# Two-layer trunk: dilated attention, long convolution, gated mixing and SwiGLU feed-forward

A Trainium2 kernel in Tile, and a series of changes to it. Each change is traced through the code, then its result is given.

Each layer runs `mixer` and then `ffn`. Weight pieces are loaded on SP by `prefetch`, split by `hi_of` and `lo_of` into F32R halves, and multiplied on PE with three matmuls per product. Side work (filter generation, convolution, attention) is written as generators that `tick()` advances, at most two at a time, between the projections' matmuls. PE instructions keep the order of the code, while the other engines' ready work may be reordered under the tracked dependencies. Every tag owns a fixed number of slots (8 `ps` banks, 17 `big`, 5 `hi` and 5 `lo`, 8 `t512`), and a tile takes its slot at its first write and gives it back after its last reader.

## The inputs

The reference program's inputs, by name, type and shape:

~~~text
x: float32 [1, 256, 1024]
norm_mix_pre: float32 [2, 1024]
norm_mix_post: float32 [2, 1024]
norm_ffn_pre: float32 [2, 1024]
norm_ffn_post: float32 [2, 1024]
w_in: float32 [2, 1024, 7680]
conv_w: float32 [2, 3, 3072]
conv_b: float32 [2, 3072]
filt_w1: float32 [2, 33, 64]
filt_b1: float32 [2, 64]
filt_freq1: float32 [2, 64]
filt_w2: float32 [2, 64, 64]
filt_b2: float32 [2, 64]
filt_freq2: float32 [2, 64]
filt_w3: float32 [2, 64, 4096]
hyena_bias: float32 [2, 2, 1024]
w_o_attn: float32 [2, 512, 1024]
w_o_hyena: float32 [2, 1024, 1024]
w_gate: float32 [2, 1024, 2048]
b_gate: float32 [2, 2048]
w_out: float32 [2, 1024, 1024]
w_gate_up: float32 [2, 1024, 5632]
w_down: float32 [2, 2816, 1024]
~~~

## The kernel

This version passes the check below.

~~~python
import math
import numpy as np
import concourse.bass as bass
from concourse import mybir
from concourse.masks import make_identity
F32 = mybir.dt.float32
F32R = mybir.dt.float32r
BF16 = mybir.dt.bfloat16
AF = mybir.ActivationFunctionType
OP = mybir.AluOpType
PSUM = bass.MemoryType.PSUM
P = 128
D = 1024
L = 256
DEPTH = 2
KT = D // P
D_FF = 2816
NF = D_FF // P
SCALE = 128 ** -0.5
EPS = 1e-6
MAGIC = 1.5 * 2.0 ** 23
POOL_LO = 5
PC_H, PC_G, PC_OH, PC_OA, PC_OUT, PC_GU, PC_DN = 0, 24, 40, 48, 52, 60, 104
N_PIECES = 126
def trunk(tc, nc, a, out):
    import contextlib
    from collections import deque
    es = contextlib.ExitStack()
    with es:
        es.enter_context(tc.manual_schedule(engines={mybir.EngineType.PE}))
        pool = lambda name, bufs=1, **kw: es.enter_context(tc.tile_pool(name=name, bufs=bufs, **kw))
        cst = pool("cst")
        wp = pool("wp")
        big = pool("big")
        sm = pool("sm")
        ps = pool("ps", space=PSUM)
        def acc():
            return ps.tile([P, 512], F32, tag="ps", bufs=8, name="acc")
        pst = psm = acc
        def bigt(dt=F32, name="big"):
            return big.tile([P, 1024], dt, tag="big", bufs=17, name=name)
        def t512(name):
            return sm.tile([P, 512], F32, tag="t512", bufs=8, name=name)
        def r512(name):
            return sm.tile([P, 512], F32R, tag="r512", bufs=8, name=name)
        def f256(name, dt=F32):
            return sm.tile([P, L], dt, tag="f256", bufs=4, name=name)
        def s1(name):
            return sm.tile([P, 1], F32, tag="s1", bufs=12, name=name)
        def mm(o, lT, r, start, stop):
            nc.tensor.matmul(o, lT, r, start=start, stop=stop)
        def mm3(o, lh, ll, rh, rl, start, stop):
            mm(o, lh, rh, start, False)
            mm(o, lh, rl, False, False)
            mm(o, ll, rh, False, stop)
        def hi_of(o, i):
            nc.scalar.activation(o, i, AF.Copy)
        def lo_of(o, i, h, eng=None):
            (eng or nc.vector).tensor_tensor(o, i, h, op=OP.subtract)
        vtt = nc.vector.tensor_tensor
        ptt = nc.gpsimd.tensor_tensor
        stt = nc.vector.scalar_tensor_tensor
        active, queue = [], deque()
        def tick(most=2):
            while queue and len(active) < most:
                active.append(queue.popleft())
            for g in list(active):
                if next(g, "end") == "end":
                    active.remove(g)
        def drain():
            while active or queue:
                tick()
        TAIL = 6
        START = 6
        def order():
            for l in range(DEPTH):
                for p in range(24):
                    yield a["wq"][l, p], 768, "big" if p in (2, 4) else "wp"
                for p in range(PC_H, PC_OH):
                    yield a["wa"][l, p], 1024, "wp"
                for p in range(24, 48):
                    yield a["wq"][l, p], 768, "wp"
                for p in range(PC_OH, N_PIECES):
                    k = p - PC_OUT
                    w = "big" if 2 <= k < 5 or (l == 1 and 16 <= p - PC_DN < 19) else "wp"
                    yield a["wa"][l, p], 1024, w
        source = order()
        ready = deque()
        count = [0]
        def prefetch():
            nxt = next(source, None)
            if nxt is None:
                return
            src, n, where = nxt
            raw = wp.tile([P, 1024], F32, tag="raw", bufs=3, name="raw")
            nc.sync.dma_start(raw[:, :n], src)
            if where == "big":
                h, lo = bigt(F32R, name="whi"), bigt(F32R, name="wlo")
            else:
                h = wp.tile([P, 1024], F32R, tag="hi", bufs=5, name="whi")
                lo = wp.tile([P, 1024], F32R, tag="lo", bufs=5, name="wlo")
            hi_of(h[:, :n], raw[:, :n])
            count[0] += 1
            lo_of(lo[:, :n], raw[:, :n], h[:, :n], nc.gpsimd if POOL_LO and count[0] % POOL_LO == 0 else None)
            ready.append((h, lo))
        def piece():
            while len(ready) < 3:
                n = len(ready)
                prefetch()
                if len(ready) == n:
                    break
            return ready.popleft()
        X = [cst.tile([P, D], F32, name=f"X{i}") for i in range(2)]
        for i in range(2):
            nc.sync.dma_start(X[i], a["x"][i * P:(i + 1) * P, :])
        ident = cst.tile([P, P], F32, name="ident")
        make_identity(nc, ident)
        mh = cst.tile([P, 1], F32, name="mh")
        nc.vector.memset(mh, -0.5)
        rope = cst.tile([P, 2, 2, 96], F32, name="rope")
        mask = cst.tile([P, 2, 512], F32, name="mask")
        cw = cst.tile([P, DEPTH, 24, 4], F32, name="cw")
        bgt = cst.tile([P, DEPTH, 16], F32, name="bgt")
        fpar = cst.tile([P, DEPTH, 4], F32, name="fpar")
        fw1 = cst.tile([33, DEPTH, 64], F32, name="fw1")
        fw2 = cst.tile([64, DEPTH, P], F32, name="fw2")
        zT = cst.tile([33, L], F32, name="zT")
        dft_h = cst.tile([P, 4, P], F32R, name="dft_h")
        dft_l = cst.tile([P, 4, P], F32R, name="dft_l")
        inv = cst.tile([P, 4, P], F32, name="inv")
        gst = [cst.tile([P, 2, P], F32R, name=f"gst{l}") for l in range(DEPTH)]
        def load_filter_consts():
            nc.sync.dma_start(zT, a["zT"])
            nc.sync.dma_start(fw1, a["fw1"])
            nc.sync.dma_start(fw2, a["fw2"])
            nc.sync.dma_start(fpar, a["fpar"])
            nc.sync.dma_start(bgt, a["bg"])
        def load_consts():
            nc.sync.dma_start(cw, a["cw"])
            nc.sync.dma_start(inv, a["dft"][:, 512:1024].rearrange("p (a b) -> p a b", a=4))
            t = t512("dftraw")
            nc.sync.dma_start(t, a["dft"][:, 0:512])
            hv, lv = (x[:, :, :].rearrange("p a b -> p (a b)") for x in (dft_h, dft_l))
            hi_of(hv, t)
            lo_of(lv, t, hv)
            nc.sync.dma_start(rope, a["rope"])
            nc.sync.dma_start(mask, a["mask"])
        def sine(o, pre, n, par, c0):
            arg = f256("arg")[:n]
            nc.vector.tensor_scalar(arg, pre, par[:n, c0:c0 + 1], par[:n, c0 + 1:c0 + 2], op0=OP.add, op1=OP.mult)
            k = f256("kk")[:n]
            nc.vector.tensor_scalar(k, arg, 1.0 / (2 * math.pi), MAGIC, op0=OP.mult, op1=OP.add)
            nc.vector.tensor_scalar(k, k, MAGIC, None, op0=OP.subtract)
            c1 = 6.28125
            c2 = math.floor((2 * math.pi - c1) * 2 ** 21) / 2 ** 21
            c3 = 2 * math.pi - c1 - c2
            for c in (c1, c2, c3):
                stt(arg, k, -c, arg, op0=OP.mult, op1=OP.add)
            nc.vector.tensor_scalar(arg, arg, math.pi, -math.pi, op0=OP.min, op1=OP.max)
            nc.scalar.activation(o, arg, AF.Sin)
        def filter_mlp(l):
            p1 = psm()
            mm(p1[:64, :L], fw1[:, l, :], zT, True, True)
            h1 = f256("h1")[:64]
            sine(h1, p1[:64, :L], 64, fpar[:, l, :], 0)
            yield
            yield
            yield
            p2 = psm()
            mm(p2[:, :L], fw2[:, l, :], h1, True, True)
            g = f256("g")
            sine(g, p2[:, :L], P, fpar[:, l, :], 2)
            gh = f256("gh", F32R)
            hi_of(gh, g)
            gv = gst[l][:, :, :].rearrange("p a b -> p (a b)")
            hi_of(gv[0:64], g[0:64])
            lo_of(gv[64:128], g[64:128], gh[64:128])
            yield
            yield
        def new_filter(l):
            K = [[[bigt(name=f"K{v}{j}{h}") for h in range(2)] for j in range(2)] for v in range(2)]
            fd = bigt(F32R, name="fd")
            def consts():
                t = t512("dftraw")
                nc.sync.dma_start(t, a["dft"][:, 1024:1536])
                hi_of(fd[:, 0:512], t)
                lo_of(fd[:, 512:1024], t, fd[:, 0:512])
                return
                yield
            return K, [consts()] + [filter_chunk(l, v, cc, K, fd) for cc in range(4) for v in range(2)]
        def filter_chunk(l, v, cc, K, fd):
            w = t512("w3")
            nc.sync.dma_start(w, a["w3"][l, v, cc])
            dec = sm.tile([P, 2, 256], F32, tag="dec", bufs=1, name="dec")
            nc.sync.dma_start(dec, a["dec"][cc])
            bb = sm.tile([P, 256], F32, tag="bb", bufs=1, name="bb")
            nc.sync.dma_start(bb, a["hyb"][l, v, cc * 256:(cc + 1) * 256].partition_broadcast(P))
            sd = t512("sd")
            ptt(sd[:, 0:256], w[:, 0:256], w[:, 256:512], op=OP.add)
            ptt(sd[:, 256:512], w[:, 0:256], w[:, 256:512], op=OP.subtract)
            sh, sl = r512("sh"), r512("sl")
            hi_of(sh, sd)
            lo_of(sl[:64], sd[:64], sh[:64], nc.gpsimd)
            yield
            yield
            Dh, Dl = [], []
            for e in range(2):
                h = psm()
                mm(h, gst[l][:, e, :], sh, True, False)
                mm(h, gst[l][0:64, e, :], sl[0:64], False, True)
                d = t512("dd")
                for q in range(2):
                    vtt(d[:, q * 256:(q + 1) * 256], h[:, q * 256:(q + 1) * 256], dec[:, e, :], op=OP.mult)
                dh, dl = r512("dh"), r512("dl")
                hi_of(dh, d)
                lo_of(dl, d, dh)
                Dh.append(dh)
                Dl.append(dl)
            yield
            yield
            hh, cq = cc // 2, cc % 2
            for s in range(2):
                z = psm()
                for e in range(2):
                    b = (2 * s + e) * P
                    mm3(z[:, e * 256:(e + 1) * 256], fd[:, b:b + P], fd[:, 512 + b:512 + b + P],
                        Dh[e][:, s * 256:(s + 1) * 256], Dl[e][:, s * 256:(s + 1) * 256], True, True)
                ev = f256("ev")
                if s == 0:
                    vtt(ev, z[:, 0:256], bb, op=OP.add)
                else:
                    nc.scalar.activation(ev, z[:, 0:256], AF.Copy)
                k0 = K[v][0][hh][:, cq * 512 + s * 256: cq * 512 + s * 256 + 256]
                k1 = K[v][1][hh][:, cq * 512 + s * 256: cq * 512 + s * 256 + 256]
                vtt(k0, z[:, 256:512], ev, op=OP.add)
                if s == 0:
                    vtt(k1, ev, z[:, 256:512], op=OP.subtract)
                else:
                    vtt(k1, z[:, 256:512], ev, op=OP.subtract)
            yield
        def gain(l, n):
            g = bigt(name="gain")
            nc.sync.dma_start(g, a["gains"][l, n].partition_broadcast(P))
            return g
        def rstd_of(halves):
            ss = sm.tile([P, 2], F32, tag="s2", bufs=4, name="ss")
            for h in range(2):
                jk = sm.tile([P, 512], BF16, tag="junk", bufs=1, name="jk")
                nc.scalar.activation(jk, halves[h], AF.Square, accum_out=ss[:, h:h + 1])
            v = s1("nv")
            ptt(v, ss[:, 0:1], ss[:, 1:2], op=OP.add)
            nc.gpsimd.tensor_scalar(v, v, 1.0 / D, EPS, op0=OP.mult, op1=OP.add)
            r = s1("nr")
            ptt(r, v, mh, op=OP.pow)
            return r
        HALF = [slice(0, 512), slice(512, 1024)]
        def post_norm(i, g, banks):
            with tc.high_priority():
                t = [t512("pn") for h in range(2)]
                for h in range(2):
                    vtt(t[h], banks[h], g[:, HALF[h]], op=OP.mult)
                r = rstd_of(banks)
                for h in range(2):
                    stt(X[i][:, HALF[h]], t[h], r, X[i][:, HALF[h]], op0=OP.mult, op1=OP.add)
        def pre_norm(i, g):
            with tc.high_priority():
                r = rstd_of([X[i][:, s] for s in HALF])
                u = bigt(name="u")
                for s in HALF:
                    stt(u[:, s], X[i][:, s], r, g[:, s], op0=OP.mult, op1=OP.mult)
            return u
        def to_cols(i, u, U):
            UH, UL = U
            with tc.high_priority():
                for h in range(2):
                    t = pst()
                    for q in range(4):
                        nc.tensor.transpose(t[:, q * P:(q + 1) * P], u[:, h * 512 + q * P: h * 512 + (q + 1) * P],
                                            ident)
                    uh = UH[:, i, 4 * h:4 * h + 4, :].rearrange("p a b -> p (a b)")
                    ul = UL[:, i, 4 * h:4 * h + 4, :].rearrange("p a b -> p (a b)")
                    hi_of(uh, t)
                    lo_of(ul, t, uh)
        def new_U():
            return (cst.tile([P, 2, KT, P], F32R, tag="UH", name="UH"),
                    cst.tile([P, 2, KT, P], F32R, tag="UL", name="UL"))
        def col_proj(U):
            UH, UL = U
            wh, wl = piece()
            o = acc()[:, :L]
            for k in range(KT):
                s = slice(k * P, (k + 1) * P)
                mm3(o, wh[:, s], wl[:, s], UH[:, :, k, :], UL[:, :, k, :], k == 0, k == KT - 1)
            return o
        def rows_of(U, o, i, pc, kk, n):
            UH, UL = U
            for k in range(2):
                kt = 2 * kk + k
                w = slice(k * n, (k + 1) * n)
                mm3(o[:, :n], UH[:, i, kt, :], UL[:, i, kt, :], pc[0][:, w], pc[1][:, w], kt == 0, kt == KT - 1)
        def row_proj(l, n, left, mid):
            banks = [[acc() for h in range(2)] for i in range(2)]
            def part(k, i, pc, lr, hs=(0, 1)):
                for h in hs:
                    mm3(banks[i][h], lr[0][:, i * P:(i + 1) * P], lr[1][:, i * P:(i + 1) * P],
                        pc[0][:, HALF[h]], pc[1][:, HALF[h]], k == 0, k == n - 1)
            held = []
            nt = mid[0]
            for k in range(n):
                pc, lr = piece(), left(k)
                part(k, 0, pc, lr)
                if k < n - nt:
                    part(k, 1, pc, lr)
                    tick()
                else:
                    held.append((k, pc, lr))
            g, g2 = gain(l, mid[1]), gain(*mid[2]) if mid[2] else None
            post_norm(0, g, banks[0])
            us = [pre_norm(0, g2)] if g2 else None
            for h in range(2):
                for k, pc, lr in held:
                    part(k, 1, pc, lr, (h,))
            post_norm(1, g, banks[1])
            if g2:
                us.append(pre_norm(1, g2))
            return us
        def ct(T, c, n=1):
            return T[c // 4][:, (c % 4) * L:(c % 4 + n) * L]
        def fold(z):
            f = z.rearrange("p c (r a) -> p c r a", r=4)[:, :, :, 0:32]
            b = z[:, :, ::-1].rearrange("p c (r a) -> p c r a", r=4)[:, :, :, 0:32]
            return f, b
        def conv(v, cc, z, xg, K):
            f, b = fold(z)
            eo = sm.tile([P, 2, 2, P], F32, tag="t512", bufs=8, name="eo")
            ptt(eo[:, 0].rearrange("p c (r a) -> p c r a", r=4), f, b, op=OP.add)
            ptt(eo[:, 1].rearrange("p c (r a) -> p c r a", r=4), f, b, op=OP.subtract)
            yield
            yield
            t = pst()
            for q in range(4):
                nc.tensor.transpose(t[:, q * P:(q + 1) * P], eo[:, q // 2, q % 2, :], ident)
            nh, nl = r512("nh"), r512("nl")
            hi_of(nh, t)
            lo_of(nl, t, nh)
            yield
            Y = []
            for j in range(2):
                zz = psm()
                for s in range(2):
                    mm3(zz[:, s * 256:(s + 1) * 256], dft_h[:, 2 * s + j, :], dft_l[:, 2 * s + j, :],
                        nh[:, s * 256:(s + 1) * 256], nl[:, s * 256:(s + 1) * 256], True, True)
                Kt = K[v][j][cc // 2][:, (cc % 2) * 512:(cc % 2) * 512 + 512]
                t1, t2 = t512("t1"), t512("t2")
                vtt(t1, zz, Kt, op=OP.mult)
                vtt(t2[:, 0:256], zz[:, 0:256], Kt[:, 256:512], op=OP.mult)
                vtt(t2[:, 256:512], zz[:, 256:512], Kt[:, 0:256], op=OP.mult)
                ptt(t1[:, 0:256], t1[:, 0:256], t1[:, 256:512], op=OP.subtract)
                ptt(t1[:, 256:512], t2[:, 0:256], t2[:, 256:512], op=OP.add)
                Y.append(t1)
            yield
            yield
            pq = psm()
            for c in range(2):
                for s in range(2):
                    w = slice(s * 256 + c * P, s * 256 + (c + 1) * P)
                    for j in range(2):
                        mm(pq[:, w], Y[j][:, w], inv[:, 2 * s + j, :], j == 0, j == 1)
            pe = f256("pe")
            nc.scalar.activation(pe, pq[:, 0:256], AF.Copy)
            ys = t512("ys")
            vtt(ys[:, 0:256], pq[:, 256:512], pe, op=OP.add)
            vtt(ys[:, 256:512], pe, pq[:, 256:512], op=OP.subtract)
            f, b = fold(xg)
            for q, w in enumerate((f, b)):
                ptt(w, w, ys[:, q * 256:(q + 1) * 256].rearrange("p (c r a) -> p c r a", c=2, r=4), op=OP.mult)
            yield
            yield
        def shortconv(l, y, u, c):
            w = [cw[:, l, c, q:q + 1] for q in range(4)]
            nc.scalar.activation(y, u, AF.Identity, bias=w[3], scale=w[1])
            stt(y[:, 64:256], u[:, 0:192], w[0], y[:, 64:256], op0=OP.mult, op1=OP.add)
            stt(y[:, 0:192], u[:, 64:256], w[2], y[:, 0:192], op0=OP.mult, op1=OP.add)
            stt(y[:, 1:64], u[:, 192:255], w[0], y[:, 1:64], op0=OP.mult, op1=OP.add)
            stt(y[:, 192:255], u[:, 1:64], w[2], y[:, 192:255], op0=OP.mult, op1=OP.add)
        def rotary(xq, i):
            xq = xq.rearrange("p (h d) -> p h d", d=P)
            x1, x2 = xq[:, :, 0:16], xq[:, :, 16:32]
            cs, sn = (rope[:, i, q, 0:48].rearrange("p (h d) -> p h d", d=16) for q in range(2))
            rt = sm.tile([P, 4, 48], F32, tag="rt", bufs=2, name="rt")
            v4 = [rt[:, q, :].rearrange("p (h d) -> p h d", d=16) for q in range(4)]
            ptt(v4[0], x1, cs, op=OP.mult)
            ptt(v4[1], x2, sn, op=OP.mult)
            ptt(v4[2], x2, cs, op=OP.mult)
            ptt(v4[3], x1, sn, op=OP.mult)
            ptt(x1, v4[0], v4[1], op=OP.subtract)
            ptt(x2, v4[2], v4[3], op=OP.add)
        def attend(s, qk, vt, OT):
            GG = [bigt(name="G") for _ in range(2)]
            G = [GG[0][:, 0:512], GG[0][:, 512:1024], GG[1][:, 0:512]]
            for g in range(3):
                t = pst()
                for q in range(4):
                    j, i = q // 2, q % 2
                    nc.tensor.transpose(t[:, q * P:(q + 1) * P], qk[i][:, j * 384 + g * P: j * 384 + (g + 1) * P],
                                        ident)
                if g < 2:
                    nc.scalar.activation(G[g], t, AF.Copy)
                else:
                    nc.vector.tensor_copy(G[g], t)
                if g:
                    yield
            S = bigt(name="S")
            for i in range(2):
                sp = psm()
                mm(sp[:, 0:256], G[0][:, i * P:(i + 1) * P], G[0][:, 256:512], True, True)
                for g in (1, 2):
                    mm(sp[:, P + g * P:2 * P + g * P], G[g][:, i * P:(i + 1) * P],
                       G[g][:, 256 + i * P:256 + (i + 1) * P], True, True)
                Si = S[:, HALF[i]]
                mx, nm, den, rd = s1("mx"), s1("nm"), s1("den"), s1("rd")
                nc.vector.tensor_tensor_reduce(out=Si, in0=sp, in1=mask[:, i, :], scale=1.0, scalar=-3.0e38,
                                               op0=OP.add, op1=OP.max, accum_out=mx)
                nc.gpsimd.tensor_scalar(nm, mx, -SCALE, None, op0=OP.mult)
                nc.scalar.activation(Si, Si, AF.Exp, bias=nm, scale=SCALE, accum_out=den)
                nc.vector.reciprocal(rd, den)
                nc.vector.tensor_scalar(Si, Si, rd, None, op0=OP.mult)
            yield
            yield
            yield
            PT = bigt(name="PT")
            for i in range(2):
                t = pst()
                for q in range(4):
                    nc.tensor.transpose(t[:, q * P:(q + 1) * P], S[:, i * 512 + q * P:i * 512 + (q + 1) * P], ident)
                if i:
                    nc.scalar.activation(PT[:, HALF[i]], t, AF.Copy)
                else:
                    nc.vector.tensor_copy(PT[:, HALF[i]], t)
            yield
            op = psm()
            for i in range(2):
                for b in range(4):
                    kt = b if b < 2 else i
                    g = 0 if b < 2 else b - 1
                    w = slice(kt * 384 + g * P, kt * 384 + (g + 1) * P)
                    mm(op[:, i * P:(i + 1) * P], vt[:, w], PT[:, i * 512 + b * P:i * 512 + (b + 1) * P], b == 0, b == 3)
            w = slice(s * L, (s + 1) * L)
            hi_of(OT[0][:, w], op[:, :L])
            lo_of(OT[1][:, w], op[:, :L], OT[0][:, w])
            yield
        def qkv_out(j, i, o, qk, vt):
            if j < 2:
                w = slice(j * 384, (j + 1) * 384)
                nc.scalar.activation(qk[i][:, w], o[:, :384], AF.Copy)
                rotary(qk[i][:, w], i)
            else:
                nc.scalar.activation(vt[:, i * 384:(i + 1) * 384], o[:, :384], AF.Copy)
        def mixer(l, us, K):
            U = new_U()
            qk = [bigt(name="qk") for i in range(2)]
            o = [[acc() for i in range(2)] for j in range(2)]
            pcs = []
            to_cols(0, us[0], U)
            for n in range(START):
                pcs.append(piece())
                rows_of(U, o[n // 4][0], 0, pcs[n], n % 4, 384)
            to_cols(1, us[1], U)
            for n in range(START):
                rows_of(U, o[n // 4][1], 1, pcs[n], n % 4, 384)
            for n in range(START, 8):
                pc = piece()
                for i in range(2):
                    rows_of(U, o[n // 4][i], i, pc, n % 4, 384)
            for j in range(2):
                for i in range(2):
                    qkv_out(j, i, o[j][i], qk, None)
            OT = bigt(F32R, name="OTH"), bigt(F32R, name="OTL")
            def slot(s, qk):
                vt = bigt(name="vt")
                for j in range(3) if s else (2,):
                    o = [acc() for i in range(2)]
                    for kk in range(4):
                        pc = piece()
                        for i in range(2):
                            rows_of(U, o[i], i, pc, kk, 384)
                        if kk < 3:
                            tick()
                    for i in range(2):
                        qkv_out(j, i, o[i], qk, vt)
                    tick()
                return attend(s, qk, vt, OT)
            queue.append(slot(0, qk))
            queue.append(slot(1, [bigt(name="qk") for i in range(2)]))
            X1 = [bigt(name="X1") for h in range(2)]
            X2 = [bigt(name="X2") for h in range(2)]
            for cc in range(4):
                hv = t512("hv")
                for T, c0 in ((None, 0), (X1, 8), (X2, 16)):
                    for q in range(2):
                        c = 2 * cc + q
                        shortconv(l, ct(T, c) if T else hv[:, q * L:(q + 1) * L], col_proj(U), c0 + c)
                        tick()
                x1c, x2c = (ct(T, 2 * cc, 2).rearrange("p (c n) -> p c n", c=2) for T in (X1, X2))
                hvc = hv[:, :].rearrange("p (c n) -> p c n", c=2)
                def both(cc=cc, hvc=hvc, x1c=x1c, x2c=x2c):
                    yield from conv(0, cc, hvc, x1c, K)
                    yield from conv(1, cc, x1c, x2c, K)
                queue.append(both())
            GT = [bigt(name="GT") for h in range(4)]
            for c in range(16):
                nc.scalar.activation(ct(GT, c), col_proj(U), AF.Sigmoid, bias=bgt[:, l, c:c + 1])
                tick()
            for s in (2, 3):
                att = slot(s, [bigt(name="qk") for i in range(2)])
                if s == 2:
                    drain()
                queue.append(att)
            ZH, ZL = [], []
            for h in range(2):
                zh, zl = bigt(F32R, name="zh"), bigt(F32R, name="zl")
                hi_of(zh, X2[h])
                lo_of(zl, X2[h], zh)
                ZH.append(zh)
                ZL.append(zl)
            for c in range(8):
                wh, wl = piece()
                o = acc()
                for k in range(KT):
                    s = slice(k * P, (k + 1) * P)
                    mm3(o[:, :L], wh[:, s], wl[:, s], ct(ZH, k), ct(ZL, k), k == 0, k == KT - 1)
                vtt(ct(GT, 8 + c), ct(GT, 8 + c), o[:, :L], op=OP.mult)
                tick()
            drain()
            MH = [bigt(F32R, name="MH") for h in range(2)]
            ML = [bigt(F32R, name="ML") for h in range(2)]
            for c in range(8):
                if c % 2 == 0:
                    wh, wl = piece()
                o = acc()
                for k in range(4):
                    s = slice((c % 2) * 512 + k * P, (c % 2) * 512 + (k + 1) * P)
                    mm3(o[:, :L], wh[:, s], wl[:, s], ct([OT[0]], k), ct([OT[1]], k), k == 0, k == 3)
                g0 = ct(GT, c)
                vtt(g0, g0, o[:, :L], op=OP.mult)
                vtt(g0, g0, ct(GT, 8 + c), op=OP.add)
                hi_of(ct(MH, c), g0)
                lo_of(ct(ML, c), g0, ct(MH, c))
            return row_proj(l, KT, lambda k: (ct(MH, k), ct(ML, k)), (TAIL, 1, (l, 2)))
        def ffn(l, us):
            U = new_U()
            HF = [bigt(name="HF") for f in range(6)]
            o = [acc() for i in range(2)]
            pcs = []
            hn = t512("hn")
            for i in range(2):
                to_cols(i, us[i], U)
                for n in range(4):
                    if i == 0:
                        pcs.append(piece())
                    rows_of(U, o[i], i, pcs[n], n, 512)
                sl = f256("silu")
                nc.scalar.activation(sl, o[i][:, 0:256], AF.Silu)
                vtt(hn[:, i * 256:(i + 1) * 256], o[i][:, 256:512], sl, op=OP.mult)
            def first():
                yield
                t = pst()
                for q in range(4):
                    f, i = q // 2, q % 2
                    nc.tensor.transpose(t[:, q * P:(q + 1) * P], hn[:, i * 256 + f * P:i * 256 + (f + 1) * P], ident)
                nc.scalar.activation(HF[0][:, 0:512], t, AF.Copy)
                yield
            queue.appendleft(first())
            for f in range(2, NF):
                oa, ob = col_proj(U), col_proj(U)
                sl = f256("silu")
                nc.scalar.activation(sl, oa, AF.Silu)
                vtt(ct(HF, f), ob, sl, op=OP.mult)
                tick()
            def left(f):
                hs = r512("hs")
                hi_of(hs[:, :L], ct(HF, f))
                lo_of(hs[:, L:], ct(HF, f), hs[:, :L])
                return hs[:, :L], hs[:, L:]
            return row_proj(l, NF, left, (3, 3, (l + 1, 0)) if l + 1 < DEPTH else (TAIL, 3, None))
        g = gain(0, 0)
        for _ in range(3):
            prefetch()
        load_filter_consts()
        us = [pre_norm(i, g) for i in range(2)]
        queue.extend(filter_mlp(l) for l in range(DEPTH))
        K, jobs = new_filter(0)
        queue.extend(jobs)
        load_consts()
        for l in range(DEPTH):
            us = mixer(l, us, K)
            if l + 1 < DEPTH:
                K, jobs = new_filter(l + 1)
                queue.extend(jobs)
            us = ffn(l, us)
        for i in range(2):
            nc.sync.dma_start(out[i * P:(i + 1) * P, :], X[i])
PERM = 4 * (np.arange(L) % 64) + np.arange(L) // 64
def _tables():
    c = {}
    inv = (np.float32(500000.0) ** (-np.arange(0, 32, 2, dtype=np.float32) / np.float32(32))).astype(np.float32)
    ang = PERM.astype(np.float32)[:, None] * inv[None, :]
    rope = np.stack([np.cos(ang), np.sin(ang)], 1).astype(np.float32)
    rope = np.tile(rope, (1, 1, 6)).reshape(2, P, 2, 96).transpose(1, 0, 2, 3)
    c["rope"] = np.ascontiguousarray(rope)
    mask = np.full((P, 2, 512), -1e30, np.float32)
    for i in range(2):
        tq = PERM[i * P:(i + 1) * P][:, None]
        ok0 = np.abs(tq - PERM[None, :]) <= 64
        tk = PERM[i * P:(i + 1) * P][None, :]
        ok1 = (tq % 4 == tk % 4) & (np.abs(tq - tk) <= 256)
        ok2 = (tq % 16 == tk % 16) & (np.abs(tq - tk) <= 1024)
        mask[:, i, :][np.concatenate([ok0, ok1, ok2], 1)] = 0.0
    c["mask"] = mask
    m = np.arange(P)
    n = 4 * (m % 32) + m // 32
    freq = 2 * np.pi * (np.arange(256) + 0.5) / 512
    fr = [freq[:P], freq[255 - m]]
    blocks = []
    for fn in (np.cos, np.sin):
        for j in range(2):
            blocks.append(fn((n[:, None] - 127.5) * fr[j][None, :]))
    for fn in (np.cos, np.sin):
        for j in range(2):
            blocks.append(fn(fr[j][:, None] * (n[None, :] - 127.5)) / 256)
    for fn in (np.cos, np.sin):
        for e in range(2):
            blocks.append(fn((2 * m[:, None] + e) * freq[None, :P]))
    c["dft"] = np.concatenate(blocks, 1).astype(np.float32)
    t = np.linspace(0.0, 1.0, L, dtype=np.float32)[:, None]
    w = (2.0 * np.pi * np.arange(L, dtype=np.float32)[:, None] / L).astype(np.float32)
    f = np.linspace(1e-4, 15, 16, dtype=np.float32)[None, :]
    z = np.concatenate([t, np.cos(f * w), -np.sin(f * w)], -1).astype(np.float32)
    eo = np.concatenate([np.arange(0, L, 2), np.arange(1, L, 2)])
    c["zT"] = np.ascontiguousarray(z[eo].T)
    deltas = np.linspace(math.log(1e-2) / 1.5, math.log(1e-2) / 0.3, D, dtype=np.float32)
    dec = np.exp(-t * np.abs(deltas)[None, :]).astype(np.float32)[eo]
    c["dec"] = np.ascontiguousarray(dec.reshape(2, P, 4, 256).transpose(2, 1, 0, 3))
    return c
def _col_pieces(w):
    k, n = w.shape
    return w.reshape(k // P, P, n // P, P).transpose(2, 1, 0, 3).reshape(n // P, P, k)
def _pack(i):
    d = _tables()
    d["x"] = np.ascontiguousarray(i["x"][0][PERM])
    d["gains"] = np.stack([i["norm_mix_pre"], i["norm_mix_post"], i["norm_ffn_pre"], i["norm_ffn_post"]], 1)
    wa = np.empty((DEPTH, N_PIECES, P, 1024), np.float32)
    wq = np.empty((DEPTH, 48, P, 768), np.float32)
    for l in range(DEPTH):
        win = i["w_in"][l]
        hv, x1, x2 = (_col_pieces(win[:, 4608 + q * D:4608 + (q + 1) * D]) for q in range(3))
        for cc in range(4):
            c = slice(2 * cc, 2 * cc + 2)
            wa[l, PC_H + 6 * cc:PC_H + 6 * cc + 6] = np.concatenate([hv[c], x1[c], x2[c]])
        wa[l, PC_G:PC_G + 16] = _col_pieces(i["w_gate"][l])
        wa[l, PC_OH:PC_OH + 8] = _col_pieces(i["w_o_hyena"][l])
        wa[l, PC_OA:PC_OA + 4] = _col_pieces(i["w_o_attn"][l]).reshape(4, 2, P, 512).transpose(0, 2, 1, 3).reshape(
            4, P, 1024)
        wa[l, PC_OUT:PC_OUT + 8] = i["w_out"][l].reshape(8, P, D)
        gu = i["w_gate_up"][l].reshape(D, 2, D_FF)
        wa[l, PC_GU:PC_GU + 4] = gu[:, :, :256].reshape(4, 2, P, 512).transpose(0, 2, 1, 3).reshape(4, P, 1024)
        for q in range(2):
            wa[l, PC_GU + 4 + q:PC_GU + 44:2] = _col_pieces(gu[:, q, 256:])
        wa[l, PC_DN:PC_DN + NF] = i["w_down"][l].reshape(NF, P, D)
        q = win[:, :4608].reshape(4, 2, P, 3, 3, 4, P)
        wq[l] = q.transpose(5, 3, 0, 2, 1, 4, 6).reshape(48, P, 768)
    d["wa"], d["wq"] = wa, wq
    cwb = np.concatenate([i["conv_w"], i["conv_b"][:, None, :]], 1)
    d["cw"] = np.ascontiguousarray(cwb.reshape(DEPTH, 4, 24, P).transpose(3, 0, 2, 1))
    d["bg"] = np.ascontiguousarray(i["b_gate"].reshape(DEPTH, 16, P).transpose(2, 0, 1))
    fp = np.stack([i["filt_b1"], i["filt_freq1"], i["filt_b2"], i["filt_freq2"]], -1)
    d["fpar"] = np.ascontiguousarray(np.concatenate([fp, fp], 1).transpose(1, 0, 2))
    d["fw1"] = np.ascontiguousarray(i["filt_w1"].transpose(1, 0, 2))
    w2 = i["filt_w2"]
    d["fw2"] = np.ascontiguousarray(np.concatenate([w2, w2], 2).transpose(1, 0, 2))
    w3 = i["filt_w3"].reshape(DEPTH, 64, 2, 2, 4, 256).transpose(0, 2, 4, 1, 3, 5)
    w3 = w3.reshape(DEPTH, 2, 4, 64, 512)
    d["w3"] = np.ascontiguousarray(np.concatenate([w3, w3], 3))
    d["hyb"] = i["hyena_bias"]
    return d
_OUT_SHAPE = (L, D)
def kernel(**inputs):
    import concourse.bacc as _bacc
    import concourse.tile as _tile
    from concourse.bass_utils import run_bass_kernel_spmd as _run
    arrays = {k: np.ascontiguousarray(v) for k, v in _pack({k: np.asarray(v) for k, v in inputs.items()}).items()}
    nc = _bacc.Bacc("TRN2", target_bir_lowering=False, num_devices=1)
    feeds, aps = {}, {}
    for name, v in arrays.items():
        feeds[f"in_{name}_dram"] = v
        aps[name] = nc.dram_tensor(f"in_{name}_dram", v.shape, mybir.dt.from_np(v.dtype), kind="ExternalInput").ap()
    out = nc.dram_tensor("out_0_dram", _OUT_SHAPE, F32, kind="ExternalOutput").ap()
    with _tile.TileContext(nc, schedule_with_timeline_sim=True) as tc:
        trunk(tc, nc, aps, out)
    r = _run(nc, [feeds], core_ids=[0])
    y = r.results[0]["out_0_dram"]
    res = np.empty((1, L, D), np.float32)
    res[0, PERM] = y
    return res
~~~

## The check

Each version is built for the chip and then run in the instruction-level simulator with its race detector on. The run must end, and the outputs must be finite and agree with the reference within bounds. A version can fail by a data race (a PSUM bank conflict among them), a semaphore race, a deadlock, NaN or inf, wrong values, a read of memory that it has not written, or a refusal by the build. The simulator fills memory that was never written with NaN and refuses most reads of bytes that still belong to an earlier tile. Tile gives a tile its slot at its first write; tiles of one tag take their slots in the order in which the code first writes them, while other ready work may be reordered; a deadlock over slots is found when the kernel is built.

## Change 1, to the kernel above

~~~diff
--- before.py
+++ after.py
@@ -27,7 +27,7 @@
     from collections import deque
     es = contextlib.ExitStack()
     with es:
-        es.enter_context(tc.manual_schedule(engines={mybir.EngineType.PE}))
+        es.enter_context(tc.manual_schedule(engines={mybir.EngineType.PE, mybir.EngineType.DVE}))
         pool = lambda name, bufs=1, **kw: es.enter_context(tc.tile_pool(name=name, bufs=bufs, **kw))
         cst = pool("cst")
         wp = pool("wp")
@@ -122,9 +122,10 @@
         cw = cst.tile([P, DEPTH, 24, 4], F32, name="cw")
         bgt = cst.tile([P, DEPTH, 16], F32, name="bgt")
         fpar = cst.tile([P, DEPTH, 4], F32, name="fpar")
-        fw1 = cst.tile([33, DEPTH, 64], F32, name="fw1")
-        fw2 = cst.tile([64, DEPTH, P], F32, name="fw2")
-        zT = cst.tile([33, L], F32, name="zT")
+        fc = bigt(name="fc")
+        zT = fc[0:33, 0:256]
+        fw1 = fc[0:33, 256:384].rearrange("p (l a) -> p l a", l=DEPTH)
+        fw2 = fc[0:64, 384:640].rearrange("p (l a) -> p l a", l=DEPTH)
         dft_h = cst.tile([P, 4, P], F32R, name="dft_h")
         dft_l = cst.tile([P, 4, P], F32R, name="dft_l")
         inv = cst.tile([P, 4, P], F32, name="inv")
@@ -144,7 +145,9 @@
             hi_of(hv, t)
             lo_of(lv, t, hv)
             nc.sync.dma_start(rope, a["rope"])
-            nc.sync.dma_start(mask, a["mask"])
+            t = bigt(name="mask32")
+            nc.sync.dma_start(t, a["mask"].rearrange("p a b -> p (a b)"))
+            nc.gpsimd.tensor_copy(mask[:, :, :].rearrange("p a b -> p (a b)"), t)
         def sine(o, pre, n, par, c0):
             arg = f256("arg")[:n]
             nc.vector.tensor_scalar(arg, pre, par[:n, c0:c0 + 1], par[:n, c0 + 1:c0 + 2], op0=OP.add, op1=OP.mult)
@@ -246,20 +249,18 @@
             ss = sm.tile([P, 2], F32, tag="s2", bufs=4, name="ss")
             for h in range(2):
                 jk = sm.tile([P, 512], BF16, tag="junk", bufs=1, name="jk")
-                nc.scalar.activation(jk, halves[h], AF.Square, accum_out=ss[:, h:h + 1])
-            v = s1("nv")
-            ptt(v, ss[:, 0:1], ss[:, 1:2], op=OP.add)
-            nc.gpsimd.tensor_scalar(v, v, 1.0 / D, EPS, op0=OP.mult, op1=OP.add)
-            r = s1("nr")
+                nc.scalar.activation(jk, halves[h], AF.Square, scale=D ** -0.5, accum_out=ss[:, h:h + 1])
+            v, r = s1("nv"), s1("nr")
+            nc.gpsimd.tensor_scalar(v, ss[:, 0:1], ss[:, 1:2], EPS, op0=OP.add, op1=OP.add)
             ptt(r, v, mh, op=OP.pow)
             return r
         HALF = [slice(0, 512), slice(512, 1024)]
         def post_norm(i, g, banks):
             with tc.high_priority():
                 t = [t512("pn") for h in range(2)]
+                r = rstd_of(banks)
                 for h in range(2):
                     vtt(t[h], banks[h], g[:, HALF[h]], op=OP.mult)
-                r = rstd_of(banks)
                 for h in range(2):
                     stt(X[i][:, HALF[h]], t[h], r, X[i][:, HALF[h]], op0=OP.mult, op1=OP.add)
         def pre_norm(i, g):
~~~

The change puts DVE under `manual_schedule` beside PE, moves `zT`, `fw1` and `fw2` into one `big` tile, stages the mask through another, and reworks `rstd_of` and `post_norm`. Two things are to be checked: whether each `lo_of` of a piece prefetched in the `START` loop gets its `lo` slot without waiting on later DVE work, and whether `fc` and `mask32` fit the 17 `big` slots.

`order()` sends pieces 2 and 4 to `big` and pieces 0, 1, 3, 5, 6 and 7 to `wp`, where `hi` and `lo` have 5 slots each. Three pieces are prefetched before `mixer`, so `piece()` prefetches pieces 3 to 7 at n = 1 to 5 of the `START` loop. Pieces 0, 1, 3, 5 and 6 fill both tags. Piece 7 has `count[0]` 8, so its `lo_of` is DVE work traced ahead of `to_cols(1, us[1], U)`.

DVE stands at that `lo_of`, which needs a `lo` slot and a `hi` tile that itself has no slot. The five holders are last read by the `rows_of` calls for i = 1, after `to_cols(1, us[1], U)`. The first such call stops PE at its third matmul, which reads `UL[:, 1]`. `lo_of(ul, t, uh)` writes that, behind the blocked DVE instruction. The circle is closed with 0 of 5 slots free.

The `big` first writes so far are the gain, pieces 2 and 4 (four tiles), `fc`, two `u` and `mask32`: 9 of 17, so that place holds.

Verdict: it deadlocks.

Result: the version deadlocked.

~~~text
DeadlockException: Deadlock detected!
Tile dec_619 (needed by I-620, InstDMACopy from kernel.py::198) is waiting for a slot of tag 'dec' (without tag= or offset=, a tile's tag is its name) of pool 'sm' (bufs=1); all of that tag's slots are held by dec_572.
Tile bb_621 (needed by I-622, InstDMACopy from kernel.py::200) is waiting for a slot of tag 'bb' (without tag= or offset=, a tile's tag is its name) of pool 'sm' (bufs=1); all of that tag's slots are held by bb_574.
Tile whi_240 (needed by I-242, InstActivation from kernel.py::57) is waiting for a slot of tag 'hi' of pool 'wp' (bufs=5); all of that tag's slots are held by whi_104, whi_192, whi_216, whi_228, whi_98.
[cut]
~~~

## Change 2, to the kernel above

~~~diff
--- before.py
+++ after.py
@@ -27,7 +27,7 @@
     from collections import deque
     es = contextlib.ExitStack()
     with es:
-        es.enter_context(tc.manual_schedule(engines={mybir.EngineType.PE}))
+        es.enter_context(tc.manual_schedule(engines={mybir.EngineType.PE, mybir.EngineType.DVE, mybir.EngineType.Activation, mybir.EngineType.Pool, mybir.EngineType.SP}))
         pool = lambda name, bufs=1, **kw: es.enter_context(tc.tile_pool(name=name, bufs=bufs, **kw))
         cst = pool("cst")
         wp = pool("wp")
~~~

The change extends `manual_schedule` from PE alone to PE, DVE, Activation, Pool and SP. Two things are to be checked: whether each `t512` first write, with `hv` tiles waiting in `queue`, finds a slot freed by work traced before it, and whether `hi_of` and `lo_of` of pieces prefetched in the `START` loop get slots without waiting on the later `to_cols(1, us[1], U)`.

Tag `t512` has 8 slots. Up to the end of the `START` loop its only first write is `t = t512("dftraw")` in `load_consts`. The `hv` tiles are written by `shortconv` inside `for cc in range(4)`, and no `tick()` comes before the `slot` calls ahead of that loop. At most one slot of 8 is taken when the second place is met, so `t512` does not decide.

Pieces 2 and 4 go to `big`; pieces 0, 1, 3, 5 and 6 take the five `hi` slots. At n = 5 `piece()` prefetches piece 7, the sixth `wp` piece, before `to_cols(1, us[1], U)` is traced.

Activation, now in code order, stops at piece 7's `hi_of`, waiting for a `hi` slot. The earliest release is piece 0's, after `rows_of(U, o[n // 4][1], 1, pcs[n], n % 4, 384)` at n = 0 on PE. That call reads `UH[:, 1]`, written by `hi_of(uh, t)` in `to_cols(1, us[1], U)`. That `hi_of` sits behind piece 7's on Activation. The slot waits for PE, PE for Activation, and Activation for the slot.

Verdict: it deadlocks.

Result: the version deadlocked.

~~~text
DeadlockException: Deadlock detected!
Tile whi_242 (needed by I-244, InstActivation from kernel.py::57) is waiting for a slot of tag 'hi' of pool 'wp' (bufs=5); all of that tag's slots are held by whi_100, whi_106, whi_194, whi_218, whi_230.
Tile raw_375 (needed by I-376, InstDMACopy from kernel.py::96) is waiting for a slot of tag 'raw' (without tag= or offset=, a tile's tag is its name) of pool 'wp' (bufs=3); all of that tag's slots are held by raw_240, raw_302, raw_320.
If the tiles on a line above must be live at the same time, raise bufs= for their tag or give some of them another tag.
  line 698, in kernel: with _tile.TileContext(nc, schedule_with_timeline_sim=True) as tc:
~~~

## Change 3, to the kernel above

~~~diff
--- before.py
+++ after.py
@@ -246,20 +246,18 @@
             ss = sm.tile([P, 2], F32, tag="s2", bufs=4, name="ss")
             for h in range(2):
                 jk = sm.tile([P, 512], BF16, tag="junk", bufs=1, name="jk")
-                nc.scalar.activation(jk, halves[h], AF.Square, accum_out=ss[:, h:h + 1])
-            v = s1("nv")
-            ptt(v, ss[:, 0:1], ss[:, 1:2], op=OP.add)
-            nc.gpsimd.tensor_scalar(v, v, 1.0 / D, EPS, op0=OP.mult, op1=OP.add)
-            r = s1("nr")
+                nc.scalar.activation(jk, halves[h], AF.Square, scale=D ** -0.5, accum_out=ss[:, h:h + 1])
+            v, r = s1("nv"), s1("nr")
+            nc.gpsimd.tensor_scalar(v, ss[:, 0:1], ss[:, 1:2], EPS, op0=OP.add, op1=OP.add)
             ptt(r, v, mh, op=OP.pow)
             return r
         HALF = [slice(0, 512), slice(512, 1024)]
         def post_norm(i, g, banks):
             with tc.high_priority():
                 t = [t512("pn") for h in range(2)]
+                r = rstd_of(banks)
                 for h in range(2):
                     vtt(t[h], banks[h], g[:, HALF[h]], op=OP.mult)
-                r = rstd_of(banks)
                 for h in range(2):
                     stt(X[i][:, HALF[h]], t[h], r, X[i][:, HALF[h]], op0=OP.mult, op1=OP.add)
         def pre_norm(i, g):
@@ -298,7 +296,7 @@
                 kt = 2 * kk + k
                 w = slice(k * n, (k + 1) * n)
                 mm3(o[:, :n], UH[:, i, kt, :], UL[:, i, kt, :], pc[0][:, w], pc[1][:, w], kt == 0, kt == KT - 1)
-        def row_proj(l, n, left, mid):
+        def row_proj(l, n, left, mid, late=()):
             banks = [[acc() for h in range(2)] for i in range(2)]
             def part(k, i, pc, lr, hs=(0, 1)):
                 for h in hs:
~~~

The change folds the 1/D factor into the `Square` activation, adds both half sums and `EPS` in one Pool `tensor_scalar`, calls `rstd_of` before the gain multiplies, and gives `row_proj` an unused `late` parameter. Two things are to be checked: whether `v` still equals the mean square plus `EPS`, and whether `rstd_of(banks)` and the multiplies both read finished, unmodified `banks` in the new order.

Per half, the activation now squares `D ** -0.5` times the input. The Trainium skill's page "ScalarE: Activation LUTs" gives `func(scale * in + bias)`, so each element becomes x²/1024. The scale is 1/32, a power of two. `accum_out` leaves each half's sum in one column of `ss`, and `tensor_scalar` forms `ss[:, 0:1]` plus `ss[:, 1:2]` plus `EPS`. The former lines multiplied the sum of the unscaled squares by 1/D and added `EPS`, so `v` is the same quantity. `jk` is BF16, but nothing reads it.

In `row_proj`, `part(k, 0, pc, lr)` has run up to `k == n - 1`, the stopping matmul, before `post_norm(0, g, banks[0])`. For `banks[1]` the `held` loop ends on the same k in each half. `rstd_of` writes only `jk`, `ss`, `v` and `r`; `vtt(t[h], banks[h], g[:, HALF[h]], op=OP.mult)` writes only `t[h]`. Both are readers of `banks`, so swapping them changes no value, and same-bank accesses by two engines are serialized. The `t512` first writes keep their order, since `rstd_of` uses other tags.

Verdict: it passes the check.

Result: the version passed the check.

## Change 4, on top of change 3

~~~diff
--- before.py
+++ after.py
@@ -122,9 +122,10 @@
         cw = cst.tile([P, DEPTH, 24, 4], F32, name="cw")
         bgt = cst.tile([P, DEPTH, 16], F32, name="bgt")
         fpar = cst.tile([P, DEPTH, 4], F32, name="fpar")
-        fw1 = cst.tile([33, DEPTH, 64], F32, name="fw1")
-        fw2 = cst.tile([64, DEPTH, P], F32, name="fw2")
-        zT = cst.tile([33, L], F32, name="zT")
+        fc = bigt(name="fc")
+        zT = fc[0:33, 0:256]
+        fw1 = fc[0:33, 256:384].rearrange("p (l a) -> p l a", l=DEPTH)
+        fw2 = fc[0:64, 384:640].rearrange("p (l a) -> p l a", l=DEPTH)
         dft_h = cst.tile([P, 4, P], F32R, name="dft_h")
         dft_l = cst.tile([P, 4, P], F32R, name="dft_l")
         inv = cst.tile([P, 4, P], F32, name="inv")
@@ -315,9 +316,12 @@
             g, g2 = gain(l, mid[1]), gain(*mid[2]) if mid[2] else None
             post_norm(0, g, banks[0])
             us = [pre_norm(0, g2)] if g2 else None
+            queue.extend(late)
             for h in range(2):
                 for k, pc, lr in held:
                     part(k, 1, pc, lr, (h,))
+                    if late:
+                        tick()
             post_norm(1, g, banks[1])
             if g2:
                 us.append(pre_norm(1, g2))
@@ -462,21 +466,28 @@
             to_cols(0, us[0], U)
             for n in range(START):
                 pcs.append(piece())
+                if n == START - 2:
+                    to_cols(1, us[1], U)
                 rows_of(U, o[n // 4][0], 0, pcs[n], n % 4, 384)
-            to_cols(1, us[1], U)
+                tick()
             for n in range(START):
                 rows_of(U, o[n // 4][1], 1, pcs[n], n % 4, 384)
+                tick()
             for n in range(START, 8):
                 pc = piece()
                 for i in range(2):
                     rows_of(U, o[n // 4][i], i, pc, n % 4, 384)
+                tick()
             for j in range(2):
                 for i in range(2):
                     qkv_out(j, i, o[j][i], qk, None)
             OT = bigt(F32R, name="OTH"), bigt(F32R, name="OTL")
-            def slot(s, qk):
+            def slot(s, qk, then=None):
                 vt = bigt(name="vt")
                 for j in range(3) if s else (2,):
+                    if j == 2 and then:
+                        drain()
+                        then()
                     o = [acc() for i in range(2)]
                     for kk in range(4):
                         pc = piece()
@@ -509,18 +520,19 @@
             for c in range(16):
                 nc.scalar.activation(ct(GT, c), col_proj(U), AF.Sigmoid, bias=bgt[:, l, c:c + 1])
                 tick()
+            ZH, ZL = [], []
+            def z_split():
+                for h in range(2):
+                    zh, zl = bigt(F32R, name="zh"), bigt(F32R, name="zl")
+                    hi_of(zh, X2[h])
+                    lo_of(zl, X2[h], zh)
+                    ZH.append(zh)
+                    ZL.append(zl)
             for s in (2, 3):
-                att = slot(s, [bigt(name="qk") for i in range(2)])
+                att = slot(s, [bigt(name="qk") for i in range(2)], z_split if s == 3 else None)
                 if s == 2:
                     drain()
                 queue.append(att)
-            ZH, ZL = [], []
-            for h in range(2):
-                zh, zl = bigt(F32R, name="zh"), bigt(F32R, name="zl")
-                hi_of(zh, X2[h])
-                lo_of(zl, X2[h], zh)
-                ZH.append(zh)
-                ZL.append(zl)
             for c in range(8):
                 wh, wl = piece()
                 o = acc()
@@ -545,7 +557,7 @@
                 hi_of(ct(MH, c), g0)
                 lo_of(ct(ML, c), g0, ct(MH, c))
             return row_proj(l, KT, lambda k: (ct(MH, k), ct(ML, k)), (TAIL, 1, (l, 2)))
-        def ffn(l, us):
+        def ffn(l, us, late):
             U = new_U()
             HF = [bigt(name="HF") for f in range(6)]
             o = [acc() for i in range(2)]
@@ -576,16 +588,17 @@
                 vtt(ct(HF, f), ob, sl, op=OP.mult)
                 tick()
             def left(f):
-                hs = r512("hs")
+                hs = sm.tile([P, 512], F32R, tag="hs", bufs=3, name="hs")
                 hi_of(hs[:, :L], ct(HF, f))
                 lo_of(hs[:, L:], ct(HF, f), hs[:, :L])
                 return hs[:, :L], hs[:, L:]
-            return row_proj(l, NF, left, (3, 3, (l + 1, 0)) if l + 1 < DEPTH else (TAIL, 3, None))
+            return row_proj(l, NF, left, (3, 3, (l + 1, 0)) if l + 1 < DEPTH else (TAIL, 3, None),
+                            late)
         g = gain(0, 0)
+        us = [pre_norm(i, g) for i in range(2)]
         for _ in range(3):
             prefetch()
         load_filter_consts()
-        us = [pre_norm(i, g) for i in range(2)]
         queue.extend(filter_mlp(l) for l in range(DEPTH))
         K, jobs = new_filter(0)
         queue.extend(jobs)
@@ -594,8 +607,10 @@
             us = mixer(l, us, K)
             if l + 1 < DEPTH:
                 K, jobs = new_filter(l + 1)
-                queue.extend(jobs)
-            us = ffn(l, us)
+                queue.extend(jobs[:-2])
+                jobs = jobs[-2:]
+            us = ffn(l, us, jobs)
+            jobs = []
         for i in range(2):
             nc.sync.dma_start(out[i * P:(i + 1) * P, :], X[i])
 PERM = 4 * (np.arange(L) % 64) + np.arange(L) // 64
~~~

The change moves the filter constants into a `big` tile, adds ticks, moves `to_cols(1, ...)` and the `zh`/`zl` split earlier, defers two filter chunks, and gives `hs` its own three-slot tag. Two things are to be checked: whether `X2` is final when `z_split` reads it, and whether three `hs` slots cover every `hs` tile kept in `held` by each `ffn` call's `row_proj`.

`z_split` is called in `slot` for s = 3 at `j == 2`, directly after `drain()`, which ticks until `active` and `queue` are empty. The four `both()` generators, whose `conv(1, cc, x1c, x2c, K)` multiplies `X2` in place, are therefore traced before `hi_of(zh, X2[h])`, and the read depends on those writes. `X2` is final.

`left(f)` makes one `hs` tile per k, and the tag has 3 slots. For k of at least `n - nt` the tile stays in `held`, and its last reader is `part(k, 1, pc, lr, (h,))` with h = 1. Layer 0 passes 3, so k = 19, 20 and 21 need three slots. Layer 1 passes `TAIL`, which is 6, so k = 16 to 21 need six.

In layer 1, k = 16, 17 and 18 take all three slots. The `hi_of` for k = 19 waits for one of them. Each is released only by a matmul of the `held` loop. PE keeps code order, and `part(k, 0, pc, lr)` for k = 19 stands before that loop and needs the unwritten tile. The tile waits for the slot, the slot for the loop, and the loop for the tile.

Verdict: it deadlocks.

Result: the version deadlocked.

~~~text
DeadlockException: Deadlock detected!
Tile hs_12516 (needed by I-12517, InstActivation from kernel.py::57) is waiting for a slot of tag 'hs' (without tag= or offset=, a tile's tag is its name) of pool 'sm' (bufs=3); all of that tag's slots are held by hs_12471, hs_12486, hs_12501.
If the tiles on a line above must be live at the same time, raise bufs= for their tag or give some of them another tag.
  line 711, in kernel: with _tile.TileContext(nc, schedule_with_timeline_sim=True) as tc:
~~~

## Change 5, to the kernel above

~~~diff
--- before.py
+++ after.py
@@ -27,7 +27,7 @@
     from collections import deque
     es = contextlib.ExitStack()
     with es:
-        es.enter_context(tc.manual_schedule(engines={mybir.EngineType.PE}))
+        es.enter_context(tc.manual_schedule(engines={mybir.EngineType.PE, mybir.EngineType.Activation}))
         pool = lambda name, bufs=1, **kw: es.enter_context(tc.tile_pool(name=name, bufs=bufs, **kw))
         cst = pool("cst")
         wp = pool("wp")
~~~

The change adds the Activation engine to `manual_schedule`, so its instructions, like those of PE, keep the order in which the code issues them. Two things are to be checked: whether each `hi_of` of a piece prefetched in the `START` loop gets its `hi` slot without waiting on the later `to_cols(1, us[1], U)`, and whether Activation's `t512` and `big` first writes find slots freed by earlier work.

`wp` gives `hi` five slots. `order()` puts pieces 2 and 4 in `big`, so pieces 0, 1, 3, 5 and 6 fill them. With three pieces prefetched ahead, `piece()` at n = 5 of the `START` loop prefetches piece 7, the sixth for `hi`. Its `hi_of` is an Activation instruction traced before `to_cols(1, us[1], U)`.

Activation now stands at that `hi_of` until a holder is released. Pieces 0, 1, 3 and 5 wait for `rows_of(U, o[n // 4][1], 1, pcs[n], n % 4, 384)`, and piece 6 for the loop after it. PE, in code order, stops at the first of those calls, which reads `UH[:, 1]`. Its writer is `hi_of(uh, t)` in `to_cols(1, us[1], U)`, queued on Activation behind piece 7. Five slots are held, none can be released, and the circle is closed.

At this point `t512` has one first write, the `dftraw` DMA, against 8 slots. `big` has seven: the gain, two `u` and the halves of pieces 2 and 4, against 17. Activation's own first writes there, the two `whi` tiles, find room, so the second place does not decide.

Verdict: it deadlocks.

Result: the version deadlocked.

~~~text
DeadlockException: Deadlock detected!
Tile dec_621 (needed by I-622, InstDMACopy from kernel.py::195) is waiting for a slot of tag 'dec' (without tag= or offset=, a tile's tag is its name) of pool 'sm' (bufs=1); all of that tag's slots are held by dec_574.
Tile bb_623 (needed by I-624, InstDMACopy from kernel.py::197) is waiting for a slot of tag 'bb' (without tag= or offset=, a tile's tag is its name) of pool 'sm' (bufs=1); all of that tag's slots are held by bb_576.
Tile whi_242 (needed by I-244, InstActivation from kernel.py::57) is waiting for a slot of tag 'hi' of pool 'wp' (bufs=5); all of that tag's slots are held by whi_100, whi_106, whi_194, whi_218, whi_230.
[cut]
~~~
